# A change to a kernel

A Trainium2 kernel in Tile for eight cores. Each change is traced through the code before it is run; then its result is given, and at the end why.

## The inputs

From the reference program:

~~~python
D_MODEL = 2048
BATCH = 1
SEQ = 512
DEPTH = 1
D_CONV = D_MODEL // 2
CONV_WIDTH = 31
D_POOL = D_MODEL // 2
POOL_WINDOWS = (2, 4, 8, 16)
N_POOL_GROUPS = len(POOL_WINDOWS)
POOL_GROUP_DIM = D_POOL // N_POOL_GROUPS
N_BRANCHES = 2
D_IN_PROJ = 2 * D_CONV + D_POOL + N_BRANCHES * D_MODEL
D_FF = 5632
FFN_CONV_WIDTH = 3
PLE_DIM = 256
EPS = 1e-6
kernel_name = "hybrid_conformer_pool_gated_block"
_drawn_inputs = setup_float32
def setup_float32(seed: int = 0) -> dict:
    key = jax.random.key(0)
    ks = jax.random.split(key, 32)
    nrm = lambda k, shape, scale: jax.random.normal(k, shape, jnp.float32) * scale
    gain = lambda k, n: 1.0 + 0.01 * jax.random.normal(k, (n,), jnp.float32)
    return {
        "x": nrm(ks[0], (BATCH, SEQ, D_MODEL), 1.0),
        "p": nrm(ks[1], (DEPTH, BATCH, SEQ, PLE_DIM), 1.0),
        "mix_pre_g": gain(ks[2], D_MODEL),
        "w_in": nrm(ks[3], (D_MODEL, D_IN_PROJ), D_MODEL ** -0.5),
        "conv_a_w": nrm(ks[4], (CONV_WIDTH, D_CONV), CONV_WIDTH ** -0.5),
        "conv_a_b": nrm(ks[5], (D_CONV,), 0.01),
        "ln_a_g": gain(ks[6], D_CONV),
        "ln_a_b": nrm(ks[7], (D_CONV,), 0.01),
        "w_a_out": nrm(ks[8], (D_CONV, D_MODEL), D_CONV ** -0.5),
        "pool_w": nrm(ks[9], (N_POOL_GROUPS, POOL_GROUP_DIM, POOL_GROUP_DIM), POOL_GROUP_DIM ** -0.5),
        "pool_scale": 1.0 + 0.1 * jax.random.normal(ks[10], (D_POOL,), jnp.float32),
        "w_b_out": nrm(ks[11], (D_POOL, D_MODEL), D_POOL ** -0.5),
        "w_o": nrm(ks[12], (D_MODEL, D_MODEL), D_MODEL ** -0.5),
        "mix_post_g": gain(ks[13], D_MODEL),
        "ffn_pre_g": gain(ks[14], D_MODEL),
        "w_up": nrm(ks[15], (D_MODEL, 2 * D_FF), D_MODEL ** -0.5),
        "conv_f_w": nrm(ks[16], (FFN_CONV_WIDTH, 2 * D_FF), FFN_CONV_WIDTH ** -0.5),
        "conv_f_b": nrm(ks[17], (2 * D_FF,), 0.01),
        "w_down": nrm(ks[18], (D_FF, D_MODEL), D_FF ** -0.5),
        "ffn_post_g": gain(ks[19], D_MODEL),
        "w_ple": nrm(ks[20], (PLE_DIM, D_MODEL), PLE_DIM ** -0.5),
        "w_ple_gate": nrm(ks[21], (D_MODEL, D_MODEL), D_MODEL ** -0.5),
        "ple_post_g": gain(ks[22], D_MODEL),
    }
def setup_float32(seed=0):
    import zlib
    import numpy as np
    out = dict(_drawn_inputs(seed))
    spreads = {}
    factors = {'mix_pre_g': 6.708,
     'conv_a_b': 23.226,
     'ln_a_g': 46.657,
     'ln_a_b': 49.544,
     'mix_post_g': 30.668,
     'ffn_pre_g': 36.441,
     'conv_f_b': 37.076,
     'ffn_post_g': 173.955,
     'ple_post_g': 200.0}
    for name, (base, spread) in spreads.items():
        noise = np.random.default_rng([zlib.crc32(name.encode()), seed]).standard_normal(out[name].shape)
        drawn = base * np.exp(spread * noise) if base else spread * noise
        out[name] = __import__('jax').numpy.asarray(drawn.astype(out[name].dtype))
    for name, factor in factors.items():
        out[name] = (out[name] * factor).astype(out[name].dtype)
    return out
def setup_inputs():
    return {k: jnp.asarray(v).astype(jnp.bfloat16) for k, v in setup_float32(0).items()}
~~~

## The kernel

This version passes the check below.

~~~python
from concourse import bass, mybir
from concourse.libnrt import logical_to_physical_core_id
from concourse.masks import make_identity
from concourse.replica_groups import get_dma_mask_from_physical
G8 = [list(range(8))]
BF = mybir.dt.bfloat16
F32 = mybir.dt.float32
F16 = mybir.dt.float16
I32 = mybir.dt.int32
ALU = mybir.AluOpType
AF = mybir.ActivationFunctionType
AX = mybir.AxisListType
EPS = 1e-6
KB = 1024
ALL = ("core_a", "core_b", "hbm")
def input_shard_spec():
    return {
        "conv_a_w": (None, ALL),
        "conv_a_b": (ALL,),
        "ln_a_g": (ALL,),
        "ln_a_b": (ALL,),
        "w_a_out": (None, ALL),
        "w_b_out": (None, ALL),
        "w_o": (ALL, None),
        "w_down": (ALL, None),
    }
def kernel(tc, ins, outs):
    nc = tc.nc
    out = outs[0][0]
    x = ins["x"][0]
    pin = ins["p"][0, 0]
    ds = bass.ds
    pid = nc.sync.partition_id()
    pid_v = nc.vector.partition_id()
    from contextlib import ExitStack
    es = ExitStack()
    cst = es.enter_context(tc.sbuf_pool(name="cst", bufs=1))
    ar = es.enter_context(tc.sbuf_pool(name="arena", bufs=1))
    agp = es.enter_context(tc.sbuf_pool(name="agp", bufs=1))
    wk = es.enter_context(tc.sbuf_pool(name="wk", bufs=2))
    psm = es.enter_context(tc.psum_pool(name="psm", bufs=7))
    pss = es.enter_context(tc.psum_pool(name="pss", bufs=1))
    def at(name, shape, off, dt=BF, **kw):
        return ar.tile(shape, dt, name=name, offset=int(off * KB), **kw)
    xt = at("xt", [128, 4, 2048], 0)
    hT = at("hT", [128, 16, 512], 50, F16)
    win_ag = at("win_ag", [128, 16, 128], 16)
    win_av = at("win_av", [128, 16, 128], 20)
    win_b = at("win_b", [128, 16, 128], 24)
    win_ga = at("win_ga", [128, 16, 256], 66)
    win_gb = at("win_gb", [128, 16, 256], 74)
    dg = at("dg", [128, 31, 32], 82)
    pg = at("pg", [128, 16, 32], 84)
    cv = at("cv", [128, 4, 512], 85, F16)
    pv = at("pv", [128, 4, 512], 105, F16)
    poolw = at("poolw", [128, 8, 256], 90)
    wb = at("wb", [128, 8, 256], 94)
    pwT = at("pwT", [128, 8, 256], 98)
    wa = at("wa", [128, 8, 256], 126)
    Wp = at("Wp", [128, 8, 256], 130)
    wo = at("wo", [128, 2, 2048], 134)
    sgt = at("sgt", [128, 2, 4, 256], 142, F16)
    E = mybir.EngineType
    es.enter_context(tc.manual_schedule(engines={E.PE, E.DVE, E.Activation, E.SP, E.Pool}))
    w_in = ins["w_in"]
    def win_load(t, base, wd):
        nc.sync.dma_start(out=t[:], in_=w_in[:, ds(pid * wd + base, wd)].rearrange("(j p) c -> p j c", p=128))
    prmA = cst.tile([16, 128], BF, name="prmA")
    prmB = cst.tile([57, 128], BF, name="prmB")
    prmC = cst.tile([44, 128], BF, name="prmC")
    def x_load(m):
        nc.sync.dma_start(out=xt[:, m, :], in_=x[m * 128:(m + 1) * 128, :])
    nc.scalar.dma_start(out=prmA[:], in_=ins["mix_pre_g"].rearrange("(r c) -> r c", c=128))
    for m in range(4):
        x_load(m)
    xo, pot, gb_ = [], [], []
    cfw = ins["conv_f_w"]
    cfb = ins["conv_f_b"]
    def gain(nm):
        t = cst.tile([128, 512], BF, name=nm)
        gb_.append(t)
        for q in range(4):
            d = nc.sync.dma_start(out=t[q * 32:(q + 1) * 32, :], in_=ins[nm][q * 512:(q + 1) * 512].partition_broadcast(32))
            if "h20" in sends:
                after(d, sends["h20"])
            yield
    def small_loads():
        for s in range(2):
            for k in range(3):
                nc.sync.dma_start(
                    out=prmC[s * 15 + k * 5:s * 15 + k * 5 + 5, :],
                    in_=cfw[k, ds(pid * 704 + s * 5632, 640)].rearrange("(r c) -> r c", c=128))
                yield
            nc.sync.dma_start(
                out=prmC[40:43, s * 64:(s + 1) * 64], in_=cfw[:, ds(pid * 704 + (s * 5632 + 640), 64)])
            yield
            nc.sync.dma_start(
                out=prmC[30 + s * 5:35 + s * 5, :],
                in_=cfb[ds(pid * 704 + s * 5632, 640)].rearrange("(r c) -> r c", c=128))
            yield
            nc.sync.dma_start(
                out=prmC[43:44, s * 64:(s + 1) * 64],
                in_=cfb[ds(pid * 704 + (s * 5632 + 640), 64)].unsqueeze(0))
            yield
        for h in range(2):
            t = cst.tile([128, 512], BF, name=f"xo{h}")
            xo.append(t)
            for q in range(4):
                nc.sync.dma_start(out=t[q * 32:(q + 1) * 32, :], in_=x[ds(pid * 32 + h * 256, 32), q * 512:(q + 1) * 512])
                yield
        yield from gain("mix_post_g")
    sends = {}
    small = small_loads()
    def some(n=3):
        for _ in range(n):
            next(small, None)
    for i in range(2):
        nc.sync.dma_start(
            out=win_ag[:, 8 * i:8 * i + 8, :],
            in_=w_in[i * 1024:(i + 1) * 1024, ds(pid * 128 + 1024, 128)].rearrange("(j p) c -> p j c", p=128))
    win_load(win_av, 0, 128)
    some()
    win_load(win_b, 2048, 128)
    some()
    onesf = cst.tile([128, 128], F32, name="onesf")
    nc.gpsimd.memset(onesf[:], 1.0)
    warm = cst.tile([1, 1], F32, name="warm")
    nc.scalar.activation(warm[:], onesf[0:1, 0:1], AF.Sigmoid)
    nc.scalar.dma_start(out=prmB[0:16, :], in_=ins["ffn_pre_g"].rearrange("(r c) -> r c", c=128))
    nc.scalar.dma_start(out=prmB[16:47, :], in_=ins["conv_a_w"][:, :])
    nc.scalar.dma_start(out=prmB[47:48, :], in_=ins["ln_a_g"][:].unsqueeze(0))
    nc.scalar.dma_start(out=prmB[48:49, :], in_=ins["ln_a_b"][:].unsqueeze(0))
    nc.scalar.dma_start(out=prmB[49:57, :], in_=ins["pool_scale"].rearrange("(r c) -> r c", c=128))
    cab = cst.tile([1, 128], BF, name="cab")
    nc.scalar.dma_start(out=cab[:], in_=ins["conv_a_b"][:].unsqueeze(0))
    win_load(win_ga, 3072, 256)
    some()
    win_load(win_gb, 5120, 256)
    some()
    nc.sync.dma_start(out=poolw[:], in_=ins["pool_w"].rearrange("g (h p) d -> p (g h) d", p=128))
    some()
    nc.sync.dma_start(out=wb[:], in_=ins["w_b_out"].rearrange("(j p) c -> p j c", p=128))
    some()
    nc.sync.dma_start(out=wa[:], in_=ins["w_a_out"].rearrange("(j p) c -> p j c", p=128))
    some(99)
    def wo_load(k):
        return nc.sync.dma_start(out=wo[:, k, :], in_=ins["w_o"][k * 128:(k + 1) * 128, :])
    w_up = ins["w_up"]
    wup = [ar.tile([128, 4, 1408], BF, name=f"wup{kq}", offset=o * KB) for kq, o in enumerate((0, 16, 28, 39))]
    def wup_load(kq, s):
        return nc.sync.dma_start(
            out=wup[kq][:, :, s * 704:(s + 1) * 704],
            in_=w_up[kq * 512:(kq + 1) * 512, ds(pid * 704 + s * 5632, 704)].rearrange("(j p) c -> p j c", p=128))
    for i in range(2):
        wup_load(2, i)
    identf = cst.tile([128, 128], F32, name="identf")
    make_identity(nc, identf[:])
    ident = cst.tile([128, 128], BF, name="ident")
    nc.vector.tensor_copy(ident[:], identf[:])
    ident16 = cst.tile([128, 128], F16, name="ident16")
    nc.vector.tensor_copy(ident16[:], identf[:])
    sel = cst.tile([128, 2, 32], BF, name="sel")
    nc.gpsimd.memset(sel[:], 0.0)
    base16 = cst.tile([128, 16], F32, name="base16")
    nc.vector.reduce_sum(base16[:], identf[:].rearrange("p (r a) -> p a r", a=16), axis=AX.X)
    for m in range(2):
        nc.vector.tensor_copy(sel[:, m, m * 16:(m + 1) * 16], base16[:])
    base32 = cst.tile([128, 32], F32, name="base32")
    nc.vector.reduce_sum(base32[:], identf[:].rearrange("p (q t) -> p t q", t=32), axis=AX.X)
    comb = cst.tile([128, 4, 32], F32, name="comb")
    nc.vector.tensor_scalar(comb[:], base32[:].unsqueeze(1).to_broadcast([128, 4, 32]), 1.0 / 2048, None, ALU.mult)
    onesb = cst.tile([1, 128], BF, name="onesb")
    nc.gpsimd.memset(onesb[:], 1.0)
    b32h = cst.tile([128, 32], F16, name="b32h")
    nc.vector.tensor_copy(b32h[:], base32[:])
    ctab = cst.tile([128, 8, 16], F32, name="ctab")
    etab = cst.tile([128, 8, 16], F32, name="etab")
    nc.gpsimd.memset(ctab[:], 0.0)
    nc.gpsimd.memset(etab[:], 1.0)
    for g in range(4):
        w = 2 ** (g + 1)
        nc.gpsimd.memset(ctab[:, 2 * g:2 * g + 2, 0:w], 1.0 / w)
        nc.gpsimd.memset(ctab[:, 2 * g:2 * g + 2, 0:1], 1.0 / w - 1.0)
        for t in range(w - 1):
            nc.gpsimd.memset(etab[:, 2 * g:2 * g + 2, t:t + 1], float(w) / (t + 1))
    cj = cst.tile([128, 16], F32, name="cj")
    ej = cst.tile([128, 16], F32, name="ej")
    nc.vector.tensor_copy(cj[:], ctab[:].rearrange("p a b -> p (a b)")[:, ds(pid_v * 16, 16)])
    nc.vector.tensor_copy(ej[:], etab[:].rearrange("p a b -> p (a b)")[:, ds(pid_v * 16, 16)])
    mhalf = cst.tile([128, 4], F32, name="mhalf")
    nc.gpsimd.memset(mhalf[:], -0.5)
    def rsqrt_of(src, n, tag):
        ms = wk.tile([128, n], F32, name="ms" + tag)
        nc.vector.tensor_scalar(ms[:], src, EPS, None, ALU.add)
        r = wk.tile([128, n], F32, name="rs" + tag)
        nc.gpsimd.tensor_tensor(r[:], ms[:], mhalf[:, 0:n], ALU.pow)
        return r[:]
    def drain(gen):
        for _ in gen:
            pass
    def after(d, prev):
        tc.add_manual_dep(d.ins, prev.ins.name, mybir.DependencyInfo(mybir.DependencyClass.Sync, mybir.DependencyReason.DATA), reason="dma turn")
    class Exchange:
        def __init__(self, name, **dsts):
            self.dsts, self.keys = dsts, list(dsts)
            self.cm = tc.collective(replica_groups=G8, shared_outs=list(dsts.values()), sems=len(dsts), stream=name)
            self.cc = self.cm.__enter__()
        def send(self, key, src, **pattern):
            recv, dst = self.cc.sems[self.keys.index(key)], self.dsts[key]
            inc = self.cc.remote_dma_broadcast_einops(dst, src, remote_sem=recv, **pattern)
            sends[key] = self.cc.last_trigger
            self.cc.wait_inc(recv, inc, acquire=[dst])
        def gather(self, key, src):
            self.send(key, src, repeat="R p f -> S p R f")
        def alltoall(self, key, src):
            self.send(key, src, rearrange="R (S a) f -> S (R a) f")
        def close(self):
            self.cm.__exit__(None, None, None)
    sta = cst.tile([128, 8, 8], F32, name="sta")
    pall = agp.tile([128, 8, 512], F16, name="pall", offset=0)
    sal = agp.tile([128, 8, 512], F16, name="sal", offset=8 * KB)
    sall = [sal[:, 4 * h:4 * h + 4, :].rearrange("p r (s f) -> p (r s) f", s=2) for h in range(2)]
    mixer = Exchange("mixer", stats=sta[:], pld=pall[:], silu0=sall[0], silu1=sall[1])
    pA = psm.tile([128, 16], BF, name="mm")
    nc.tensor.transpose(pA[:], prmA[:], ident[0:16, 0:16])
    gT = cst.tile([128, 16], F32, name="gT")
    nc.vector.tensor_copy(gT[:], pA[:])
    junk = at("junk", [128, 2048], 102)
    junkv = at("junkv", [128, 2048], 106)
    ssx = cst.tile([128, 4], F32, name="ssx")
    for m in range(4):
        hs = slice(m * 128, (m + 1) * 128)
        na = 7 if m == 3 else 6
        for j0, n, on_act in ((16 - na, na, True), (0, 8, False), (8, 8 - na, False)):
            tp = psm.tile([128, n, 128], BF, name="mm")
            for i in range(n):
                nc.tensor.transpose(tp[:, i, :], xt[:, m, (j0 + i) * 128:(j0 + i + 1) * 128], ident[:])
            if on_act:
                for i in range(n):
                    nc.scalar.activation(hT[:, j0 + i, hs], tp[:, i, :], AF.Copy, scale=gT[:, j0 + i:j0 + i + 1])
            else:
                nc.vector.tensor_tensor(
                    hT[:, j0:j0 + n, hs], tp[:], gT[:, j0:j0 + n].unsqueeze(2).to_broadcast([128, n, 128]), ALU.mult)
    for m in range(4):
        if m % 2 == 0:
            nc.scalar.activation(junk[:], xt[:, m, :], AF.Square, accum_out=ssx[:, m:m + 1])
        else:
            nc.vector.scalar_tensor_tensor(junkv[:], xt[:, m, :], 1.0, xt[:, m, :], ALU.mult, ALU.mult, accum_out=ssx[:, m:m + 1])
    msx = cst.tile([128, 4], F32, name="msx")
    nc.vector.tensor_scalar(msx[:], ssx[:], 1.0 / 2048, None, ALU.mult)
    rx = rsqrt_of(msx[:], 4, "x")
    rdiag = at("rdiag", [128, 4, 128], 118, F32)
    for m in range(4):
        nc.vector.tensor_scalar(rdiag[:, m, :], identf[:], rx[:, m:m + 1], None, ALU.mult)
    def proj(wt, c0):
        ps = psm.tile([128, 512], F32, name="mm")
        for k in range(16):
            nc.tensor.matmul(ps[:], wt[:, k, c0:c0 + 128], hT[:, k, :], start=(k == 0), stop=(k == 15))
        return ps
    pB = psm.tile([128, 57], BF, name="mm")
    nc.tensor.transpose(pB[:], prmB[:], ident[0:57, 0:57])
    prm = cst.tile([128, 57], F32, name="prm")
    nc.vector.tensor_copy(prm[:], pB[:])
    g2T = prm[:, 0:16]
    ps_g = proj(win_ag, 0)
    ps_v = proj(win_av, 0)
    nc.vector.tensor_tensor(dg[:], base32[:].unsqueeze(1).to_broadcast([128, 31, 32]), prm[:, 16:47].unsqueeze(2).to_broadcast([128, 31, 32]), ALU.mult)
    nc.vector.tensor_tensor(pg[:], base32[:].unsqueeze(1).to_broadcast([128, 16, 32]), cj[:].unsqueeze(2).to_broadcast([128, 16, 32]), ALU.mult)
    prb = pss.tile([128, 512], F32, name="st")
    for m in range(4):
        nc.tensor.matmul(prb[:, m * 128:(m + 1) * 128], onesf[:], rdiag[:, m, :], start=True, stop=True)
    rb = at("rb", [128, 512], 123, F32)
    nc.vector.tensor_copy(rb[:], prb[:])
    tg = wk.tile([128, 512], F32, name="f2k", bufs=3)
    nc.vector.tensor_tensor(tg[:], ps_g[:], rb[:], ALU.mult)
    sg = at("sg", [128, 512], 112, F16)
    nc.scalar.activation(sg[:], tg[:], AF.Sigmoid)
    tv = at("tv", [128, 512], 113, F16)
    nc.vector.tensor_tensor(tv[:], ps_v[:], rb[:], ALU.mult)
    abuf = at("abuf", [128, 544], 116, F16)
    nc.gpsimd.memset(abuf[:, 0:30], 0.0)
    nc.vector.tensor_tensor(abuf[:, 30:542], tv[:], sg[:], ALU.mult)
    ps_b = proj(win_b, 0)
    ub = at("ub", [128, 528], 102, F16)
    nc.gpsimd.memset(ub[:, 0:16], 0.0)
    nc.vector.tensor_tensor(ub[:, 16:528], ps_b[:], rb[:], ALU.mult)
    tpf = {}
    def fold_t(g):
        for dh in range(2):
            tpf[g, dh] = tp = psm.tile([128, 2, 128], BF, name="mm")
            for ch in range(2):
                nc.tensor.transpose(tp[:, ch, :], poolw[:, g * 2 + ch, dh * 128:(dh + 1) * 128], ident[:])
    def fold_e(g):
        for dh in range(2):
            i = g * 2 + dh
            nc.scalar.activation(pwT[:, i, :], tpf[g, dh][:].rearrange("p a b -> p (a b)"), AF.Copy, scale=prm[:, 49 + i:50 + i])
    def taps(wt, src, n, off):
        acc = [psm.tile([128, 512], F32, name="mm") for _ in range(4)]
        for t in range((n + 3) // 4):
            for i in range(4):
                for j in range(4):
                    k = 4 * t + j
                    if k < n:
                        o = off(k)
                        nc.tensor.matmul(
                            acc[i][32 * j:32 * j + 32, :], wt[32 * i:32 * i + 32, k, :], src[32 * i:32 * i + 32, o:o + 512],
                            start=(t == 0), stop=(k + 4 >= n), tile_position=(32 * i, 32 * j))
        return acc
    def evac4(dst, acc):
        for i in range(4):
            if i % 2:
                nc.scalar.copy(dst[:, i, :], acc[i][:])
            else:
                nc.vector.tensor_copy(dst[:, i, :], acc[i][:])
    psg = {}
    def gate_mm(h, i, nt, ks=range(16)):
        hs = slice(h * 256, (h + 1) * 256)
        if ks[0] == 0:
            psg[h, i, nt] = psm.tile([128, 256], F32, name="mm")
        for k in ks:
            nc.tensor.matmul(psg[h, i, nt][:], (win_ga, win_gb)[i][:, k, nt * 128:(nt + 1) * 128], hT[:, k, hs], start=(k == 0), stop=(k == 15))
    def gate_ev(h, i, nt):
        tg = wk.tile([128, 256], F32, name="c3", bufs=4)
        nc.vector.tensor_tensor(tg[:], psg[h, i, nt][:], rb[:, h * 256:(h + 1) * 256], ALU.mult)
        nc.scalar.activation(sgt[:, h, 2 * i + nt, :], tg[:], AF.Sigmoid)
    evac4(cv, taps(dg, abuf, 31, lambda k: k))
    gate_mm(0, 0, 0)
    pc2 = [psm.tile([128, 2, 128], F32, name="mm") for _ in range(2)]
    pc = [pc2[m // 2][:, m % 2, :] for m in range(4)]
    stl = cst.tile([128, 8], F32, name="stl")
    for m in range(4):
        nc.tensor.matmul(pc[m], onesb[:], cab[:], start=True, stop=False)
        for i in range(4):
            nc.tensor.matmul(pc[m][:, 32 * i:32 * i + 32], cv[:, i, m * 128:(m + 1) * 128], b32h[:], start=False, stop=(i == 3))
        if m % 2:
            nc.vector.reduce_sum(stl[:, m - 1:m + 1], pc2[m // 2][:], axis=AX.X)
    for m in range(4):
        junk2 = wk.tile([128, 512], BF, name="junk2", bufs=1)
        nc.scalar.activation(junk2[:, 0:128], pc[m], AF.Square, accum_out=stl[:, 4 + m:5 + m])
    mixer.gather("stats", stl[:])
    after(wo_load(0), sends["stats"])
    acc = taps(pg, ub, 16, lambda k: 16 - k)
    gate_ev(0, 0, 0)
    evac4(pv, acc)
    gate_mm(0, 0, 1)
    gate_ev(0, 0, 1)
    def pool_out():
        po = psm.tile([128, 512], F32, name="mm")
        for i in range(4):
            nc.tensor.matmul(po[32 * i:32 * i + 32, :], b32h[:], pv[:, i, :], start=True, stop=True, tile_position=(0, 32 * i))
        pld = at("pld", [128, 512], 121, F16)
        m16 = wk.tile([128, 16], F32, name="m16")
        nc.vector.tensor_tensor(m16[:], po[:, 0:16], ub[:, 16:32], ALU.add)
        nc.scalar.copy(pld[:, 16:512], po[:, 16:512])
        nc.vector.tensor_tensor(m16[:], m16[:], ej[:], ALU.mult)
        nc.vector.tensor_tensor(pld[:, 0:16], m16[:], ub[:, 16:32], ALU.subtract)
        mixer.gather("pld", pld[:])
    def ln_stats():
        sm = cst.tile([128, 8], F32, name="sm")
        nc.vector.reduce_sum(sm[:], sta[:].rearrange("p r s -> p s r"), axis=AX.X)
        mu = cst.tile([128, 4], F32, name="mu")
        nc.vector.tensor_scalar(mu[:], sm[:, 0:4], 1.0 / 1024, None, ALU.mult)
        mu2 = cst.tile([128, 4], F32, name="mu2")
        nc.vector.tensor_tensor(mu2[:], mu[:], mu[:], ALU.mult)
        var = cst.tile([128, 4], F32, name="var")
        nc.vector.scalar_tensor_tensor(var[:], sm[:, 4:8], 1.0 / 1024, mu2[:], ALU.mult, ALU.subtract)
        nc.vector.tensor_scalar(var[:], var[:], 0.0, None, ALU.max)
        rl = rsqrt_of(var[:], 4, "l")
        nb = cst.tile([128, 2], F32, name="nb")
        nc.vector.scalar_tensor_tensor(nb[:], mu[:, 2:4], -1.0, rl[:, 2:4], ALU.mult, ALU.mult)
        zt = at("zt", [128, 4, 128], 120, F16)
        for m in range(4):
            if m < 2:
                nc.vector.tensor_scalar(zt[:, m, :], pc[m], mu[:, m:m + 1], rl[:, m:m + 1], ALU.subtract, ALU.mult)
            else:
                nc.scalar.activation(zt[:, m, :], pc[m], AF.Identity, bias=nb[:, m - 2:m - 1], scale=rl[:, m:m + 1])
        return zt
    def fold_mm(g):
        ps = psm.tile([128, 2, 256], F32, name="mm")
        for ch in range(2):
            for dh in range(2):
                nc.tensor.matmul(ps[:, ch, :], pwT[:, g * 2 + dh, ch * 128:(ch + 1) * 128], wb[:, g * 2 + dh, :], start=(dh == 0), stop=(dh == 1))
        if g < 2:
            nc.vector.tensor_copy(Wp[:, g * 2:g * 2 + 2, :], ps[:])
        else:
            nc.scalar.copy(Wp[:, g * 2:g * 2 + 2, :], ps[:])
    pool_out()
    after(wo_load(1), sends["pld"])
    for g in range(2):
        fold_t(g)
        fold_e(g)
    gate_mm(0, 1, 0)
    for g in range(2, 4):
        fold_t(g)
        fold_e(g)
    zt = ln_stats()
    gate_mm(0, 1, 1)
    gate_ev(0, 1, 0)
    lng, lnb = prm[:, 47:48], prm[:, 48:49]
    salu = at("salu", [128, 512], 122, F16)
    tpz = []
    for h in range(2):
        tp = psm.tile([128, 2, 128], F16, name="mm")
        for m in range(2):
            nc.tensor.transpose(tp[:, m, :], zt[:, 2 * h + m, :], ident16[:])
        tpz.append(tp)
    for h in range(2):
        zz = tpz[h][:].rearrange("p a b -> p (a b)")
        sz = wk.tile([128, 256], F16, name="b1k", bufs=5)
        nc.scalar.activation(sz[:], zz, AF.Sigmoid, bias=lnb, scale=lng)
        hz = wk.tile([128, 256], F16, name="b1k", bufs=5)
        nc.vector.tensor_scalar(hz[:], zz, lng, lnb, ALU.mult, ALU.add)
        nc.vector.tensor_tensor(salu[:, h * 256:(h + 1) * 256], hz[:], sz[:], ALU.mult)
        mixer.gather(f"silu{h}", salu[:, h * 256:(h + 1) * 256])
    mixer.close()
    gate_ev(0, 1, 1)
    pC = psm.tile([128, 44], BF, name="mm")
    nc.tensor.transpose(pC[:], prmC[:], ident[0:44, 0:44])
    prc = cst.tile([128, 44], F32, name="prc")
    nc.vector.tensor_copy(prc[:], pC[:])
    for g in range(4):
        fold_mm(g)
    for a in ((0, 0), (0, 1), (3, 0)):
        after(wup_load(*a), sends["silu1"])
    wpg = [at(f"wpg{k}", [128, 2048], o) for k, o in enumerate([106 + 4 * i for i in range(10)] + [58 + 4 * i for i in range(6)])]
    def wpg_load(k):
        return nc.sync.dma_start(out=wpg[k][:], in_=ins["w_ple_gate"][k * 128:(k + 1) * 128, :])
    flip = [0]
    def evac(dst, src):
        flip[0] ^= 1
        if flip[0]:
            nc.vector.tensor_copy(dst, src)
        else:
            nc.scalar.copy(dst, src)
    def weave(main, side, slots):
        for i, _ in enumerate(main):
            if i in slots:
                next(side, None)
        drain(side)
    def reduce_m(po, rc, m):
        for q in range(4):
            nc.tensor.matmul(po[q * 32:(q + 1) * 32, :], sel[:, m, :], rc[m][:, q * 512:(q + 1) * 512],
                             start=(m == 0), stop=(m == 1), tile_position=(0, q * 32))
    def reduce8(rc):
        po = psm.tile([128, 512], F32, name="mm")
        for m in range(2):
            reduce_m(po, rc, m)
        return po
    def row_ss(src):
        ss = wk.tile([128, 1], F32, name="ss")
        jk = wk.tile([128, 512], BF, name="junk2", bufs=1)
        nc.scalar.activation(jk[:], src, AF.Square, accum_out=ss[:])
        return ss
    def row_rstd(ss):
        pt = pss.tile([128, 1], F32, name="st")
        n = ss.shape[-1]
        for c in range(n):
            nc.tensor.matmul(pt[:], comb[:].rearrange("p q t -> p (q t)"), ss[:, c:c + 1], start=(c == 0), stop=(c == n - 1))
        return rsqrt_of(pt[:], 1, "n")
    mTs, t1s, t2s = ({h: wk.tile([128, 2, 256], F16, name=n) for h in range(2)} for n in ("mT", "t1", "t2"))
    psy = {}
    def yb_mm(h, nt, rs=range(8)):
        if rs[0] == 0:
            psy[h, nt] = psm.tile([128, 256], F32, name="mm")
        for r in rs:
            nc.tensor.matmul(psy[h, nt][:], Wp[:, r, nt * 128:(nt + 1) * 128], pall[:, r, h * 256:(h + 1) * 256], start=(r == 0), stop=(r == 7))
    def yb_ev(h, nt):
        nc.vector.tensor_tensor(t2s[h][:, nt, :], psy[h, nt][:], sgt[:, h, 2 + nt, :], ALU.mult)
    def ya_mm(h, nt):
        psy[h, nt] = pya = psm.tile([128, 256], F32, name="mm")
        for r in range(8):
            nc.tensor.matmul(pya[:], wa[:, r, nt * 128:(nt + 1) * 128], sall[h][:, r, :], start=(r == 0), stop=(r == 7))
    def ya_ev(h, nt):
        nc.vector.tensor_tensor(t1s[h][:, nt, :], psy[h, nt][:], sgt[:, h, nt, :], ALU.mult)
        nc.vector.tensor_tensor(
            mTs[h][:, nt, :].rearrange("p (m s a) -> p s m a", m=2, s=8),
            t1s[h][:, nt, :].rearrange("p (s m a) -> p s m a", m=2, s=8),
            t2s[h][:, nt, :].rearrange("p (s m a) -> p s m a", m=2, s=8), ALU.add)
    bigo = [at(f"bigo{h}", [128, 2, 2048], 82 - 16 * h, F16) for h in range(2)]
    def o_part(h, m):
        groups = ((0, 1, 2, 3),) if m == 0 else ((0, 1), (2, 3))
        for chs in groups:
            ps = {ch: psm.tile([128, 512], F32, name="mm") for ch in chs}
            for k in range(2):
                for ch in chs:
                    nc.tensor.matmul(ps[ch][:], mTs[h][:, k, m * 128:(m + 1) * 128], wo[:, k, ch * 512:(ch + 1) * 512], start=(k == 0), stop=(k == 1))
            for ch in chs:
                evac(bigo[h][:, m, ch * 512:(ch + 1) * 512], ps[ch][:])
            if m:
                xo_.alltoall(f"o{h}{m}{chs[0] // 2}", bigo[h][:, m, chs[0] * 512:(chs[0] + 2) * 512])
        if not m:
            xo_.alltoall(f"o{h}{m}", bigo[h][:, m, :])
    def second():
        gate_mm(1, 0, 1)
        gate_ev(1, 0, 0)
        gate_mm(1, 1, 0, range(8))
        gate_ev(1, 0, 1)
        yield
        gate_mm(1, 1, 0, range(8, 16))
        gate_ev(1, 1, 0)
        yield
        gate_mm(1, 1, 1)
        yb_mm(1, 0, range(4))
        gate_ev(1, 1, 1)
        yield
        yb_mm(1, 0, range(4, 8))
        yb_mm(1, 1)
        yield
        yield
        yb_ev(1, 0)
        yb_ev(1, 1)
        ya_mm(1, 0)
        ya_ev(1, 0)
        ya_mm(1, 1)
        ya_ev(1, 1)
        for m in range(2):
            o_part(1, m)
    rcv_o = {h: [at(f"rcvo{h}{m}", [128, 2048], 90 + 8 * h + 4 * m, F16) for m in range(2)] for h in range(2)}
    h2a = {0: at("h2a0", [128, 8, 512], 112, F16)}
    def pieces(nm, rc):
        return {f"{nm}0": rc[0][:], **{f"{nm}1{c}": rc[1][:, c * 1024:(c + 1) * 1024] for c in range(2)}}
    xo_ = Exchange("o", **pieces("o0", rcv_o[0]), **pieces("o1", rcv_o[1]), h20=h2a[0][:])
    xh = {0: xo_}
    x1 = {}
    def norm1(h):
        po = reduce8(rcv_o[h])
        ss = row_ss(po[:])
        yield
        r = row_rstd(ss)
        pg = wk.tile([128, 512], F32, name="f2k", bufs=3)
        nc.vector.tensor_tensor(pg[:], po[:], gb_[0][:], ALU.mult)
        xx = cst.tile([128, 512], F32, name=f"x1_{h}")
        nc.vector.scalar_tensor_tensor(xx[:], pg[:], r, xo[h][:], ALU.mult, ALU.add)
        x1[h] = xx
        ss = row_ss(xx[:])
        yield
        r2 = row_rstd(ss)
        yield
        hh = wk.tile([128, 512], F16, name="b1k", bufs=5)
        nc.vector.tensor_scalar(hh[:], xx[:], r2, None, ALU.mult)
        yield
        tp = psm.tile([128, 4, 4, 32], F16, name="mm")
        for b in range(4):
            nc.tensor.transpose(tp[:, b].rearrange("p q t -> p (q t)"), hh[:, b * 128:(b + 1) * 128], ident16[:])
        hm = wk.tile([128, 4, 4, 32], F16, name="b1k", bufs=5)
        nc.vector.tensor_tensor(hm[:], tp[:], g2T.rearrange("p (q b) -> p b q", b=4).unsqueeze(3).to_broadcast([128, 4, 4, 32]), ALU.mult)
        xh[h].gather(f"h2{h}", hm[:].rearrange("p b q t -> p (b q t)"))
    gate_mm(1, 0, 0)
    for mm, ev in ((yb_mm, yb_ev), (ya_mm, ya_ev)):
        for i in range(2):
            mm(0, i)
            ev(0, i)
    for i in range(2):
        o_part(0, i)
    for a in ((3, 1), (1, 0), (1, 1)):
        after(wup_load(*a), sends["o011"])
    weave(second(), norm1(0), (0, 1, 2, 3, 4))
    for g in ("ffn_post_g", "ple_post_g"):
        drain(gain(g))
    for h in range(2):
        t = cst.tile([32, 256], BF, name=f"po{h}")
        nc.sync.dma_start(out=t[:], in_=pin[ds(pid * 32 + h * 256, 32), :])
        pot.append(t)
    xo_.close()
    h2a[1] = agp.tile([128, 8, 512], F16, name="h2a1", offset=0)
    xh[1] = Exchange("h", h21=h2a[1][:])
    def both(*gens):
        for g in gens:
            yield from g
    def merged(gen, k):
        for i, _ in enumerate(gen):
            if i != k:
                yield
    halo = cst.tile([128, 11, 2], F32, name="halo")
    acts = {}
    order = [0, 5, 1, 6, 2, 7, 3, 8, 4, 9, 10]
    ready = []
    def prep():
        i = len(ready)
        if i < 22:
            ps = psm.tile([128, 512], F32, name="mm")
            if i < 11:
                nc.vector.memset(ps[:, 0:2], 0.0)
            else:
                nc.vector.tensor_copy(ps[:, 0:2], halo[:, order[i - 11], :])
            ready.append(ps)
    def up(h):
        acts[h] = act = at(f"act{h}", [128, 6, 256], 11 if h == 0 else 146)
        hv = h2a[h][:].rearrange("p r (b q t) -> p r b q t", b=4, q=4)
        for i, j in enumerate(order):
            while len(ready) < min(22, h * 11 + i + 3):
                prep()
            ps = ready[h * 11 + i]
            for k in range(16):
                wt = wup[k // 4][:, k % 4, :]
                rhs = hv[:, :, k % 4, k // 4, :]
                if j < 10:
                    c0 = j * 128 if j < 5 else 704 + (j - 5) * 128
                    nc.tensor.matmul(ps[:, 2:258], wt[:, c0:c0 + 128], rhs, start=(k == 0), stop=(k == 15))
                else:
                    for s in range(2):
                        c0 = 640 + 704 * s
                        nc.tensor.matmul(ps[64 * s:64 * s + 64, 2:258], wt[:, c0:c0 + 64], rhs, start=(k == 0), stop=(k == 15), tile_position=(0, 64 * s))
            yield
            if h == 0:
                nc.vector.tensor_copy(halo[:, j, :], ps[:, 256:258])
            if j < 10:
                cw = [prc[:, (j // 5) * 15 + k * 5 + j % 5:(j // 5) * 15 + k * 5 + j % 5 + 1] for k in range(3)]
                cb = prc[:, 30 + j:31 + j]
            else:
                cw = [prc[:, 40 + k:41 + k] for k in range(3)]
                cb = prc[:, 43:44]
            c3 = wk.tile([128, 256], F32, name="c3", bufs=4)
            nc.scalar.activation(c3[:], ps[:, 2:258], AF.Identity, bias=cb, scale=cw[2])
            late.append((act, j, ps, cw, c3))
            if len(late) > 1:
                taps3(*late.pop(0))
    late = []
    gls = []
    def taps3(act, j, ps, cw, c3):
        nc.vector.scalar_tensor_tensor(c3[:], ps[:, 1:257], cw[1], c3[:], ALU.mult, ALU.add)
        nc.vector.scalar_tensor_tensor(c3[:], ps[:, 0:256], cw[0], c3[:], ALU.mult, ALU.add)
        if j < 5:
            gl = wk.tile([128, 256], F32, name="gl")
            nc.scalar.activation(gl[:], c3[:], AF.Gelu_apprx_tanh)
            gls.append(gl)
        elif j < 10:
            nc.vector.tensor_tensor(
                act[:, j - 5, :].rearrange("p (m s a) -> p s m a", m=2, s=8),
                gls.pop(0)[:].rearrange("p (s m a) -> p s m a", m=2, s=8),
                c3[:].rearrange("p (s m a) -> p s m a", m=2, s=8), ALU.mult)
        else:
            gl = wk.tile([128, 256], F32, name="gl")
            nc.scalar.activation(gl[0:64, :], c3[0:64, :], AF.Gelu_apprx_tanh)
            for i in range(2):
                nc.vector.tensor_tensor(
                    act[64 * i:64 * i + 64, 5, :].rearrange("p (m s a) -> p s m a", m=2, s=8),
                    gl[0:64, :].rearrange("p (s m a) -> p s m a", m=2, s=8),
                    c3[64:128, :].rearrange("p (s m a) -> p s m a", m=2, s=8), ALU.mult)
    weave(up(0), merged(norm1(1), 2), (1, 2, 4, 5))
    xh[1].close()
    wd = at("wd", [128, 6, 2048], 82)
    wdl = [
        nc.sync.dma_start(out=wd[:, 0:3, :], in_=ins["w_down"][0:384, :].rearrange("(j p) c -> p j c", p=128)),
        nc.sync.dma_start(out=wd[:, 3:5, :], in_=ins["w_down"][384:640, :].rearrange("(j p) c -> p j c", p=128)),
        *(nc.sync.dma_start(out=wd[64 * i:64 * i + 64, 5, :], in_=ins["w_down"][640:704, :]) for i in range(2)),
    ]
    wple = at("wple", [128, 2, 2048], 50)
    wdl.append(nc.sync.dma_start(out=wple[:], in_=ins["w_ple"].rearrange("(j p) c -> p j c", p=128)))
    for d in wdl + [wpg_load(k) for k in range(16)]:
        after(d, sends["h21"])
    drain(up(1))
    taps3(*late.pop(0))
    rcv_f = {}
    def down(h):
        rcv_f[h] = [at(f"rcvf{h}{m}", [128, 2048], 16 + 20 * h + 4 * m) for m in range(2)]
        xf = Exchange(f"f{h}", **pieces(f"f{h}", rcv_f[h]))
        big = at(f"bigf{h}", [128, 2, 2048], 28 * h)
        for m in range(2):
            ps = []
            for ch in range(4):
                ps.append(psm.tile([128, 512], F32, name="mm"))
                p = slice(64 * (ch % 2), 64 * (ch % 2) + 64)
                nc.tensor.matmul(ps[ch][:], acts[h][p, 5, m * 128:(m + 1) * 128], wd[p, 5, ch * 512:(ch + 1) * 512], start=True, stop=False, tile_position=(p.start, 0))
            for ch in range(4):
                for k in range(5):
                    nc.tensor.matmul(ps[ch][:], acts[h][:, k, m * 128:(m + 1) * 128], wd[:, k, ch * 512:(ch + 1) * 512], start=False, stop=(k == 4))
                yield
                evac(big[:, m, ch * 512:(ch + 1) * 512], ps[ch][:])
                if m and ch % 2:
                    xf.alltoall(f"f{h}{m}{ch // 2}", big[:, m, (ch - 1) * 512:(ch + 1) * 512])
            if not m:
                xf.alltoall(f"f{h}{m}", big[:, m, :])
        xf.close()
    def ple_p(h):
        tpp = psm.tile([128, 2, 32], BF, name="mm")
        for k in range(2):
            nc.tensor.transpose(tpp[:, k, :], pot[h][:, k * 128:(k + 1) * 128], ident[0:32, 0:32])
        pT = wk.tile([128, 2, 32], BF, name="pT")
        nc.vector.tensor_copy(pT[:], tpp[:])
        yield
        pp = psm.tile([128, 512], F32, name="mm")
        for k in range(2):
            for q in range(4):
                nc.tensor.matmul(pp[q * 32:(q + 1) * 32, :], pT[:, k, :], wple[:, k, q * 512:(q + 1) * 512], start=(k == 0), stop=(k == 1), tile_position=(0, q * 32))
        ppt = at(f"ppt{h}", [128, 512], 24 + 2 * h, F32)
        nc.scalar.copy(ppt[:], pp[:])
        pps[h] = ppt
    pps = {}
    x2s = {}
    def norm2(h):
        pf = psm.tile([128, 512], F32, name="mm")
        reduce_m(pf, rcv_f[h], 0)
        yield
        reduce_m(pf, rcv_f[h], 1)
        ss = row_ss(pf[:])
        yield
        r = row_rstd(ss)
        pg = wk.tile([128, 512], F32, name="f2k", bufs=3)
        nc.vector.tensor_tensor(pg[:], pf[:], gb_[1][:], ALU.mult)
        yield
        x2b = wk.tile([128, 512], F16, name="b1k", bufs=5)
        nc.vector.scalar_tensor_tensor(x2b[:], pg[:], r, x1[h][:], ALU.mult, ALU.add)
        yield
        tp = psm.tile([128, 4, 128], F16, name="mm")
        for b in range(4):
            nc.tensor.transpose(tp[:, b, :], x2b[:, b * 128:(b + 1) * 128], ident16[:])
        x2T = wk.tile([128, 4, 4, 32], F16, name="b1k", bufs=5)
        (nc.scalar.copy if h else nc.vector.tensor_copy)(x2T[:].rearrange("p b q t -> p b (q t)"), tp[:])
        x2s[h] = x2T
        nc.vector.scalar_tensor_tensor(x1[h][:], pg[:], r, x1[h][:], ALU.mult, ALU.add)
        yield
    pes = {}
    def ple(h):
        pes[h] = pe = psm.tile([128, 512], F32, name="mm")
        for k in range(16):
            for q in range(4):
                nc.tensor.matmul(pe[q * 32:(q + 1) * 32, :], x2s[h][:, k % 4, k // 4, :], wpg[k][:, q * 512:(q + 1) * 512], start=(k == 0), stop=(k == 15), tile_position=(0, q * 32))
            yield
    def finish(h):
        n = 1 + h
        cs = [slice(c * (512 // n), (c + 1) * (512 // n)) for c in range(n)]
        sp = wk.tile([128, 512], F32, name="f2k", bufs=3)
        e = wk.tile([128, 512], F32, name="f2k", bufs=3)
        ss = wk.tile([128, n], F32, name="ss2")
        jk = wk.tile([128, 512], BF, name="junk2", bufs=1)
        eg = wk.tile([128, 512], F32, name="f2k", bufs=3)
        for c in cs:
            nc.scalar.activation(sp[:, c], pes[h][:, c], AF.Sigmoid)
        yield
        for c in cs:
            nc.vector.tensor_tensor(e[:, c], pps[h][:, c], sp[:, c], ALU.mult)
        yield
        nc.scalar.activation(jk[:, cs[0]], e[:, cs[0]], AF.Square, accum_out=ss[:, 0:1])
        if n == 2:
            jv = wk.tile([128, 256], BF, name="junkv2", bufs=1)
            nc.vector.scalar_tensor_tensor(jv[:], e[:, cs[1]], 1.0, e[:, cs[1]], ALU.mult, ALU.mult, accum_out=ss[:, 1:2])
        yield
        r = row_rstd(ss)
        nc.vector.tensor_tensor(eg[:], e[:], gb_[2][:], ALU.mult)
        dst = evs[h]
        nc.vector.scalar_tensor_tensor(dst[:, 0, :], eg[:], r, x1[h][:], ALU.mult, ALU.add)
        recv = cc.sems[h]
        for arm in tc.SwitchCoreId([mybir.EngineType.Pool], n=256):
            me = arm.logical % 8
            first = arm.logical - me
            to = logical_to_physical_core_id(first, arm.pa.node_id)
            if me:
                cc.remote_dma(
                    dst[:, me, :], dst[:, 0, :], remote_sem=recv, pid=to % 8, routing_id=arm.pa.rid,
                    dma_engine_mask=get_dma_mask_from_physical(arm.pa.phys, to))
            else:
                inc = sum(get_dma_mask_from_physical(logical_to_physical_core_id(first + r, arm.pa.node_id), to).bit_count() for r in range(1, 8))
                cc.wait_entry_barrier(synchronizes=[])
                cc.wait_inc(recv, inc, acquire=[dst])
        for q in range(4):
            eng = nc.scalar if q % 2 and h else nc.sync
            o = out[h * 256:(h + 1) * 256, q * 512:(q + 1) * 512].rearrange("(r t) f -> t r f", t=32)
            eng.dma_start(out=o, in_=dst[q * 32:(q + 1) * 32, :, :])
    nc.scalar.activation(warm[:], onesf[0:1, 0:1], AF.Sigmoid)
    weave(down(0), both(ple_p(0), ple_p(1)), (2, 3, 4, 5))
    weave(down(1), norm2(0), (0, 1, 3, 4, 5))
    evs = [t[:].bitcast(BF) for t in (sal, h2a[1])]
    with tc.collective(replica_groups=G8, shared_outs=evs, sems=2) as cc:
        p0, n1, f0, p1 = ple(0), norm2(1), finish(0), ple(1)
        def go(gen, n):
            for _ in range(n):
                next(gen, None)
        go(p0, 1)
        go(n1, 1)
        go(p0, 8)
        go(n1, 1)
        go(p0, 3)
        go(n1, 1)
        drain(p0)
        go(f0, 1)
        go(n1, 1)
        go(f0, 1)
        drain(n1)
        go(f0, 1)
        go(p1, 7)
        drain(f0)
        drain(p1)
        drain(finish(1))
    es.close()
~~~

## The check

Each version is built for the chip and then run in the instruction-level simulator with its race detector on. The run must end, and the outputs must be finite and agree with the reference within bounds. A version can fail by a data race, a semaphore race, a deadlock, NaN or inf, wrong values, a read of memory that it has not written, or a refusal by the build. The simulator fills memory that was never written with NaN and refuses most reads of bytes that still belong to an earlier tile. Tile gives a tile its slot at its first write; tiles of one tag take their slots in the order in which the code first writes them, while other ready work may be reordered; a deadlock over slots is found when the kernel is built.

## Change 1, to the kernel above

~~~diff
--- before.py
+++ after.py
@@ -114,13 +114,15 @@
     def some(n=3):
         for _ in range(n):
             next(small, None)
-    for i in range(2):
-        nc.sync.dma_start(
-            out=win_ag[:, 8 * i:8 * i + 8, :],
-            in_=w_in[i * 1024:(i + 1) * 1024, ds(pid * 128 + 1024, 128)].rearrange("(j p) c -> p j c", p=128))
-    win_load(win_av, 0, 128)
+    def win_halves(t, base, order):
+        for i in order:
+            nc.sync.dma_start(
+                out=t[:, 8 * i:8 * i + 8, :],
+                in_=w_in[i * 1024:(i + 1) * 1024, ds(pid * 128 + base, 128)].rearrange("(j p) c -> p j c", p=128))
+    win_halves(win_ag, 1024, (1, 0))
+    win_halves(win_av, 0, (0, 1))
     some()
-    win_load(win_b, 2048, 128)
+    win_halves(win_b, 2048, (0, 1))
     some()
     onesf = cst.tile([128, 128], F32, name="onesf")
     nc.gpsimd.memset(onesf[:], 1.0)
@@ -228,6 +230,7 @@
     junk = at("junk", [128, 2048], 102)
     junkv = at("junkv", [128, 2048], 106)
     ssx = cst.tile([128, 4], F32, name="ssx")
+    sqs = []
     for m in range(4):
         hs = slice(m * 128, (m + 1) * 128)
         na = 7 if m == 3 else 6
@@ -241,8 +244,16 @@
             else:
                 nc.vector.tensor_tensor(
                     hT[:, j0:j0 + n, hs], tp[:], gT[:, j0:j0 + n].unsqueeze(2).to_broadcast([128, n, 128]), ALU.mult)
-    for m in range(4):
-        if m % 2 == 0:
+    for m in range(2):
+        sq = at(f"sq{m}", [128, 2048], 28 + 8 * m, F32)
+        nc.gpsimd.tensor_tensor(sq[:], xt[:, m, :], xt[:, m, :], ALU.mult)
+        for w in (1024, 512, 256):
+            nc.gpsimd.tensor_tensor(sq[:, 0:w], sq[:, 0:w], sq[:, w:2 * w], ALU.add)
+        sqs.append(sq)
+    for m in (2, 3, 0, 1):
+        if m < 2:
+            nc.vector.reduce_sum(ssx[:, m:m + 1], sqs[m][:, 0:256], axis=AX.X)
+        elif m == 2:
             nc.scalar.activation(junk[:], xt[:, m, :], AF.Square, accum_out=ssx[:, m:m + 1])
         else:
             nc.vector.scalar_tensor_tensor(junkv[:], xt[:, m, :], 1.0, xt[:, m, :], ALU.mult, ALU.mult, accum_out=ssx[:, m:m + 1])
@@ -252,17 +263,17 @@
     rdiag = at("rdiag", [128, 4, 128], 118, F32)
     for m in range(4):
         nc.vector.tensor_scalar(rdiag[:, m, :], identf[:], rx[:, m:m + 1], None, ALU.mult)
-    def proj(wt, c0):
+    def proj(wt, c0, ks=range(16)):
         ps = psm.tile([128, 512], F32, name="mm")
-        for k in range(16):
-            nc.tensor.matmul(ps[:], wt[:, k, c0:c0 + 128], hT[:, k, :], start=(k == 0), stop=(k == 15))
+        for i, k in enumerate(ks):
+            nc.tensor.matmul(ps[:], wt[:, k, c0:c0 + 128], hT[:, k, :], start=(i == 0), stop=(i == 15))
         return ps
     pB = psm.tile([128, 57], BF, name="mm")
     nc.tensor.transpose(pB[:], prmB[:], ident[0:57, 0:57])
     prm = cst.tile([128, 57], F32, name="prm")
     nc.vector.tensor_copy(prm[:], pB[:])
     g2T = prm[:, 0:16]
-    ps_g = proj(win_ag, 0)
+    ps_g = proj(win_ag, 0, [*range(9, 16), *range(9)])
     ps_v = proj(win_av, 0)
     nc.vector.tensor_tensor(dg[:], base32[:].unsqueeze(1).to_broadcast([128, 31, 32]), prm[:, 16:47].unsqueeze(2).to_broadcast([128, 31, 32]), ALU.mult)
     nc.vector.tensor_tensor(pg[:], base32[:].unsqueeze(1).to_broadcast([128, 16, 32]), cj[:].unsqueeze(2).to_broadcast([128, 16, 32]), ALU.mult)
@@ -490,6 +501,19 @@
                 xo_.alltoall(f"o{h}{m}{chs[0] // 2}", bigo[h][:, m, chs[0] * 512:(chs[0] + 2) * 512])
         if not m:
             xo_.alltoall(f"o{h}{m}", bigo[h][:, m, :])
+    halo = cst.tile([128, 11, 2], F32, name="halo")
+    acts = {}
+    order = [0, 5, 1, 6, 2, 7, 3, 8, 4, 9, 10]
+    ready = []
+    def prep():
+        i = len(ready)
+        if i < 22:
+            ps = psm.tile([128, 512], F32, name="mm")
+            if i < 11:
+                nc.vector.memset(ps[:, 0:2], 0.0)
+            else:
+                nc.vector.tensor_copy(ps[:, 0:2], halo[:, order[i - 11], :])
+            ready.append(ps)
     def second():
         gate_mm(1, 0, 1)
         gate_ev(1, 0, 0)
@@ -513,8 +537,10 @@
         ya_ev(1, 0)
         ya_mm(1, 1)
         ya_ev(1, 1)
-        for m in range(2):
-            o_part(1, m)
+        o_part(1, 0)
+        for _ in range(2):
+            prep()
+        o_part(1, 1)
     rcv_o = {h: [at(f"rcvo{h}{m}", [128, 2048], 90 + 8 * h + 4 * m, F16) for m in range(2)] for h in range(2)}
     h2a = {0: at("h2a0", [128, 8, 512], 112, F16)}
     def pieces(nm, rc):
@@ -571,19 +597,6 @@
         for i, _ in enumerate(gen):
             if i != k:
                 yield
-    halo = cst.tile([128, 11, 2], F32, name="halo")
-    acts = {}
-    order = [0, 5, 1, 6, 2, 7, 3, 8, 4, 9, 10]
-    ready = []
-    def prep():
-        i = len(ready)
-        if i < 22:
-            ps = psm.tile([128, 512], F32, name="mm")
-            if i < 11:
-                nc.vector.memset(ps[:, 0:2], 0.0)
-            else:
-                nc.vector.tensor_copy(ps[:, 0:2], halo[:, order[i - 11], :])
-            ready.append(ps)
     def up(h):
         acts[h] = act = at(f"act{h}", [128, 6, 256], 11 if h == 0 else 146)
         hv = h2a[h][:].rearrange("p r (b q t) -> p r b q t", b=4, q=4)
@@ -712,11 +725,13 @@
         yield
     pes = {}
     def ple(h):
-        pes[h] = pe = psm.tile([128, 512], F32, name="mm")
-        for k in range(16):
-            for q in range(4):
-                nc.tensor.matmul(pe[q * 32:(q + 1) * 32, :], x2s[h][:, k % 4, k // 4, :], wpg[k][:, q * 512:(q + 1) * 512], start=(k == 0), stop=(k == 15), tile_position=(0, q * 32))
-            yield
+        w = 512 >> h
+        pes[h] = [psm.tile([128, w], F32, name="mm") for _ in range(1 + h)]
+        for c, pe in enumerate(pes[h]):
+            for k in range(16):
+                for q in range(4):
+                    nc.tensor.matmul(pe[q * 32:(q + 1) * 32, :], x2s[h][:, k % 4, k // 4, :], wpg[k][:, q * 512 + c * w:q * 512 + c * w + w], start=(k == 0), stop=(k == 15), tile_position=(0, q * 32))
+                yield
     def finish(h):
         n = 1 + h
         cs = [slice(c * (512 // n), (c + 1) * (512 // n)) for c in range(n)]
@@ -725,13 +740,15 @@
         ss = wk.tile([128, n], F32, name="ss2")
         jk = wk.tile([128, 512], BF, name="junk2", bufs=1)
         eg = wk.tile([128, 512], F32, name="f2k", bufs=3)
-        for c in cs:
-            nc.scalar.activation(sp[:, c], pes[h][:, c], AF.Sigmoid)
-        yield
-        for c in cs:
+        for i, c in enumerate(cs):
+            nc.scalar.activation(sp[:, c], pes[h][i][:], AF.Sigmoid)
+            if n == 1:
+                yield
             nc.vector.tensor_tensor(e[:, c], pps[h][:, c], sp[:, c], ALU.mult)
-        yield
-        nc.scalar.activation(jk[:, cs[0]], e[:, cs[0]], AF.Square, accum_out=ss[:, 0:1])
+            if n == 1:
+                yield
+            if i == 0:
+                nc.scalar.activation(jk[:, c], e[:, c], AF.Square, accum_out=ss[:, 0:1])
         if n == 2:
             jv = wk.tile([128, 256], BF, name="junkv2", bufs=1)
             nc.vector.scalar_tensor_tensor(jv[:], e[:, cs[1]], 1.0, e[:, cs[1]], ALU.mult, ALU.mult, accum_out=ss[:, 1:2])
@@ -740,28 +757,31 @@
         nc.vector.tensor_tensor(eg[:], e[:], gb_[2][:], ALU.mult)
         dst = evs[h]
         nc.vector.scalar_tensor_tensor(dst[:, 0, :], eg[:], r, x1[h][:], ALU.mult, ALU.add)
-        recv = cc.sems[h]
+        ps = [slice(i * (128 // n), (i + 1) * (128 // n)) for i in range(n)]
+        recv = cc.sems[h:h + n]
         for arm in tc.SwitchCoreId([mybir.EngineType.Pool], n=256):
             me = arm.logical % 8
             first = arm.logical - me
             to = logical_to_physical_core_id(first, arm.pa.node_id)
             if me:
-                cc.remote_dma(
-                    dst[:, me, :], dst[:, 0, :], remote_sem=recv, pid=to % 8, routing_id=arm.pa.rid,
-                    dma_engine_mask=get_dma_mask_from_physical(arm.pa.phys, to))
+                for p, sem in zip(ps, recv):
+                    cc.remote_dma(
+                        dst[p, me, :], dst[p, 0, :], remote_sem=sem, pid=to % 8, routing_id=arm.pa.rid,
+                        dma_engine_mask=get_dma_mask_from_physical(arm.pa.phys, to))
             else:
                 inc = sum(get_dma_mask_from_physical(logical_to_physical_core_id(first + r, arm.pa.node_id), to).bit_count() for r in range(1, 8))
                 cc.wait_entry_barrier(synchronizes=[])
-                cc.wait_inc(recv, inc, acquire=[dst])
+                for p, sem in zip(ps, recv):
+                    cc.wait_inc(sem, inc, acquire=[dst[p]])
         for q in range(4):
-            eng = nc.scalar if q % 2 and h else nc.sync
+            eng = nc.scalar if q > 1 and h else nc.sync
             o = out[h * 256:(h + 1) * 256, q * 512:(q + 1) * 512].rearrange("(r t) f -> t r f", t=32)
             eng.dma_start(out=o, in_=dst[q * 32:(q + 1) * 32, :, :])
     nc.scalar.activation(warm[:], onesf[0:1, 0:1], AF.Sigmoid)
     weave(down(0), both(ple_p(0), ple_p(1)), (2, 3, 4, 5))
     weave(down(1), norm2(0), (0, 1, 3, 4, 5))
     evs = [t[:].bitcast(BF) for t in (sal, h2a[1])]
-    with tc.collective(replica_groups=G8, shared_outs=evs, sems=2) as cc:
+    with tc.collective(replica_groups=G8, shared_outs=evs, sems=3) as cc:
         p0, n1, f0, p1 = ple(0), norm2(1), finish(0), ple(1)
         def go(gen, n):
             for _ in range(n):
@@ -778,7 +798,7 @@
         go(f0, 1)
         drain(n1)
         go(f0, 1)
-        go(p1, 7)
+        go(p1, 5)
         drain(f0)
         drain(p1)
         drain(finish(1))
~~~

### Trace

1. The diff in order, without judgement.
- `win_halves` loads `win_ag` (halves 1, 0), `win_av` and `win_b` in two DMAs each.
- New `sqs`, with `sq0` and `sq1` `[128, 2048]` F32 in the arena at 28 and 36 KiB. They are written on Pool from `xt` and reduced on DVE into `ssx[:, 0:2]`.
- `proj` gains `ks`, and `ps_g` uses 9..15 then 0..8.
- `halo`, `acts`, `order`, `ready` and `prep` move earlier. `second()` calls `prep` twice between the two `o_part` calls (tag `mm`).
- `ple` makes a list of 1+h PSUM tiles of width `512 >> h`, and `finish` reads `pes[h][i]`.
- The final send is split over `cc.sems[h:h + n]`, with `sems=3`. Output queues become `q > 1`, and `go(p1, 7)` becomes `go(p1, 5)`.

2. Weight halves. For i=1 rows 1024..2047 go to `t[:, 8:16, :]`, and for i=0 rows 0..1023 go to `t[:, 0:8, :]`. Bases 1024, 0 and 2048 match the removed loads, so all 16 k-slices of each tile are written.

3. `proj`. `[*range(9, 16), *range(9)]` has 7 + 9 = 16 entries. i=0 is k=9 with start, i=6 is k=15, and i=15 is k=8 with stop. The weight and `hT` indices both use k, so the sum is complete and the first matmul clears the bits.

4. Arithmetic of `sq`. It starts with 2048 squares. w=1024 folds to 1024, w=512 to 512 and w=256 to 256, and `sqs[m][:, 0:256]` is reduced. The output of each fold is exactly the first input's range and the second input lies above it. Each Q7 core owns its own 16 partitions, so the fold does not cross cores. Operands are SBUF only, which suits Pool. `ssx` columns are written 2 and 3 first, then 0 and 1, so all four are filled. The values are right if the bytes are available.

5. Are the bytes at 28..44 KiB free? Arena map early on: `xt` 0–16, `win_ag` 16–20, `win_av` 20–24, `win_b` 24–28, `hT` 50–66. The `wup` tiles sit at `enumerate((0, 16, 28, 39))`. Each is 4 × 1408 × 2 = 11264 bytes, which is 11 KiB. So `wup[2]` covers 28–39 and `wup[3]` covers 39–50. `sq0` is 2048 × 4 = 8 KiB at 28–36, and `sq1` is at 36–44. `sq0` lies wholly inside `wup[2]`, and `sq1` overlaps its last 3 KiB and the first 5 KiB of `wup[3]`.

6. When is `wup[2]` written? The lines `for i in range(2): wup_load(2, i)` stand after `some(99)` and before `identf`. The diff does not move them, and they carry no `after`. They precede the `sq` loop by more than a hundred lines. `wup[2]` therefore gets its bytes at those DMAs. `wup[3]` is first written only by `after(wup_load(*a), sends["silu1"])`, later than `sq1`, so that overlap is ordinary reuse.

7. When does `wup[2]` give its bytes up? Its readers are in `up`: `wt = wup[k // 4][:, k % 4, :]` for k = 8..11, in both `up(0)` and `up(1)`. The last reader is the last chunk of `up(1)`. A tile is released after all its accessors, and no second load refreshes `wup[2]`.

8. Does this close a cycle? `nc.gpsimd.tensor_tensor(sq[:], xt[:, m, :], ...)` for m=0 needs the bytes at 28–36 and must wait for the release of `wup[2]`. That waits for the matmuls of `up(1)`. Those read `h2a[1]`, which arrives by `xh[1].gather("h21", ...)`. That value comes from `norm1(1)`, from the o exchange, from gates scaled by `rb`, from `rdiag`, from `rx = rsqrt_of(msx[:], 4, "x")`. `rx` needs `ssx[:, 0:1]`, which is the reduction of `sq0`. It also needs the Pool `pow`, which is behind the `sq` instructions on the same queue; `manual_schedule` names Pool among its engines. So `sq0` waits for `up(1)`, and `up(1)` waits for `sq0`.

9. Could the order be the other way, with `sq0` taking the bytes first and `wup_load(2, 0)` waiting for the DVE reductions? That would be sound, since the later DMA would refill the tile. It needs the Pool writes to be placed before an SP DMA that the code writes earlier. That DMA waits on no data, only its place in the SP list, while `sq0` waits for `xt` to land and for a long run of Pool memsets. How `manual_schedule` interleaves different engines' lists is not printed. With the code's order kept, the earlier tile holds the bytes. If the slot check were absent, `wup[2]` would be overwritten by squares before `up` reads it, so that reading does not save the version either.

10. `prep` in `second()`. Two `mm` tiles stay open through `o_part(1, 1)`, which opens two at a time, so four of seven are held there and `norm1(0)` has finished. `ready` then holds 2, and `up(0)` asks for 3 at i=0. `len(ready)` is below 11, so only the memset branch runs early and `halo` is not read before its writes.

11. `ple`. For h=1, w = 256, and the columns `q * 512 + c * 256` through +256 cover each 512 block over c = 0, 1. Each c has its own tile and hence its own bank; PSUM pads to one bank. Each quadrant's k=0 matmul starts its own group. `finish(0)` still yields three times, so the `go(f0, 1)` counts hold. `finish(1)` yields once and is drained. `sp[:, c]` of 256 columns matches `pes[1][i][:]`.

12. The final send. h=0 uses sems 0, and h=1 uses sems 1 and 2, out of 3. Each half is one `remote_dma` with the same mask, so each semaphore receives `inc` and its wait acquires `dst[p]`. Rows q = 0, 1 are half 0 on SP, and q = 2, 3 are half 1 on ACT. The counts agree.

13. Weighing. Everything but the placement of `sq0` and `sq1` traces clean. The overlap with the live, already loaded `wup[2]` is met at slot allocation, before anything runs. With the code's order of first writes, the `sq0` write and the `up(1)` matmuls wait on each other, so the forecast is a deadlock over slots found at build. The remaining chance rests on the builder placing the Pool write ahead of the SP load.

Verdict before the run: it deadlocks (chance of passing: 12 in 100).

### Result

The version deadlocked.

~~~text
concourse.bass_interp.DeadlockException: Deadlock detected!
Tile sq0_388 (needed by I-389, InstTensorTensor from kernel.py::249) is waiting for a slot of tag 'offset=28672 bytes=8192 bufs=1 align_bytes=32' of pool 'arena' (bufs=1); live tiles on the bytes of that tag's free slots: wup2_195.
If tiles on the same bytes must be live at the same time, give one of them other bytes, for example with offset= or a larger ring window.
Core 0, ins I-390, InstTensorTensor from kernel.py::251 deadlocked waiting for instruction I-389, InstTensorTensor from kernel.py::249 to complete in instruction I-390
Core 0, ins I-391, InstTensorTensor from kernel.py::251 deadlocked waiting for instruction I-389, InstTensorTensor from kernel.py::249 to complete in instruction I-391
Core 0, ins I-391, InstTensorTensor from kernel.py::251 deadlocked waiting for instruction I-390, InstTensorTensor from kernel.py::251 to complete in instruction I-391
Core 0, ins I-392, InstTensorTensor from kernel.py::251 deadlocked waiting for instruction I-390, InstTensorTensor from kernel.py::251 to complete in instruction I-392
Core 0, ins I-394, InstTensorTensor from kernel.py::249 deadlocked waiting for instruction I-392, InstTensorTensor from kernel.py::251 to start in instruction I-394
Core 0, ins I-396, InstTensorTensor from kernels/tile_own_0a804a
~~~

## Trying a fix

Steps 5 to 8 hold: `sq0_388` at offset 28672 waits for `wup2_195`, loaded earlier and read until `up(1)`. `sq1` also overlaps it at 36–39 KiB. Bytes 130–146 have only later first writers, `Wp`, `wo` and `sgt`, so both squares move there.

~~~diff
--- before.py
+++ after.py
@@ -246,5 +246,5 @@
                     hT[:, j0:j0 + n, hs], tp[:], gT[:, j0:j0 + n].unsqueeze(2).to_broadcast([128, n, 128]), ALU.mult)
     for m in range(2):
-        sq = at(f"sq{m}", [128, 2048], 28 + 8 * m, F32)
+        sq = at(f"sq{m}", [128, 2048], 130 + 8 * m, F32)
         nc.gpsimd.tensor_tensor(sq[:], xt[:, m, :], xt[:, m, :], ALU.mult)
         for w in (1024, 512, 256):
~~~

`sq0` takes 130–138 KiB and `sq1` 138–146, between `wa`, which ends at 130, and `act1`, which starts at 146. `sgt`, `wo` and `Wp` wait only for the two reductions, which need none of them. The arena does not grow. The risk left is a fault that the deadlock hid, chiefly in the sliced `acquire=[dst[p]]` or the split send; the PSUM counts of the early `prep` calls trace clean. Chance of passing: 82 in 100.

The patched version passed the check.

The run confirms that the move cures the fault; the patched version was not run on a chip. It gives up nothing of the change, and the sliced `acquire=[dst[p]]` passed too. Two statements need correcting. `wpg6` to `wpg9` are also first written later on 130–146. "wait only for the two reductions" is false, since `after(wo_load(0), sends["stats"])` holds `wo` for a send too. No other overlap needs mending.

## Why change 1 failed

Tiles on the same bytes cannot both be live, as the message says, and the tile written first keeps them until its last use. Before the change nothing but `wup[2]` and `wup[3]` used 28–44 KiB until `up(1)` ended; `bigf1`, `rcvf10` and `rcvf11` come there after it, in `down(1)`. That kept the early load, which has no `after`, free of any scratch tile.

On a chip. The build stops while the instructions are being ordered, so no program exists and nothing reaches a chip.

The trace in hindsight. Steps 5 to 8 decided it: the overlap and the live `wup2` are what the message reports, and the early load, the release after `up(1)` and the path from `ssx` back to `up(1)` are read from the code. Step 6 is false in a count: "more than a hundred lines" is 91, from the `wup_load(2, i)` loop to the `sq` loop, by the hunk headers; the order stands. Step 9 left open how the builder interleaves SP and Pool, which is not printed; the message settles it, since `wup2` was live when `sq0` asked for its slot. Steps 2 to 4 and 10 to 12 found no fault, and the patched version keeps that code at one changed offset.

To carry over. When a scratch tile is given a fixed arena offset, list every tile on those bytes with its first write and last reader; a prefetched weight loaded earlier holds them until its last matmul, and if that matmul depends on the scratch the build deadlocks.
